# A change to a kernel

A Trainium2 kernel in raw Bass for eight cores. Each change is traced through the code before it is run; then its result is given, and at the end why.

## The inputs

From the reference program:

~~~python
D_MODEL = 1024
BATCH = 8
SEQ = 2048
DEPTH = 1
DEC_BATCH = 128
DEC_SEQ = 1
PAST_LEN = 16384
PAGE_SIZE = 128
MIX_WIDTH = D_MODEL
POOL_WINDOWS = (2, 4, 8, 16)
POOL_GROUPS = len(POOL_WINDOWS)
POOL_WIDTH = MIX_WIDTH // 2
POOL_GC = POOL_WIDTH // POOL_GROUPS
POOL_HIST = max(POOL_WINDOWS) - 1
CONV_WIDTH = MIX_WIDTH - POOL_WIDTH
CONV_HEADS = 8
CONV_K = 3
IN_COLS = POOL_WIDTH + 3 * CONV_WIDTH
D_FF = 2816
PLE_DIM = 256
EPS = 1e-6
kernel_name = "hybrid_pool_shortconv_convffn_step"
def setup_inputs(seed: int = 0) -> dict:
    key = jax.random.key(seed)
    ks = iter(jax.random.split(key, 32))
    f32 = jnp.float32
    nrm = lambda shape, s=1.0: (jax.random.normal(next(ks), shape, f32) * s)
    gain = lambda shape: 1.0 + 0.05 * jax.random.normal(next(ks), shape, f32)
    return {
        "x_prompt": nrm((BATCH, SEQ, D_MODEL)),
        "x_sample": nrm((DEC_BATCH, DEC_SEQ, D_MODEL)),
        "state_pool": nrm((DEPTH, DEC_BATCH, POOL_HIST, POOL_WIDTH)),
        "state_conv": nrm((DEPTH, DEC_BATCH, CONV_K - 1, CONV_WIDTH)),
        "state_ffn": nrm((DEPTH, DEC_BATCH, CONV_K - 1, 2 * D_FF)),
        "p_prompt": nrm((DEPTH, BATCH, SEQ, PLE_DIM)),
        "p_sample": nrm((DEPTH, DEC_BATCH, DEC_SEQ, PLE_DIM)),
        "g_mix": gain((DEPTH, D_MODEL)),
        "w_in": nrm((DEPTH, D_MODEL, IN_COLS), D_MODEL ** -0.5),
        "w_pool": nrm((DEPTH, POOL_GROUPS, POOL_GC, POOL_GC), POOL_GC ** -0.5),
        "pool_scale": gain((DEPTH, POOL_WIDTH)),
        "conv_w": nrm((DEPTH, CONV_K, CONV_WIDTH), CONV_K ** -0.5),
        "conv_b": nrm((DEPTH, CONV_WIDTH), 0.02),
        "w_out": nrm((DEPTH, MIX_WIDTH, D_MODEL), MIX_WIDTH ** -0.5),
        "g_ffn": gain((DEPTH, D_MODEL)),
        "w_up": nrm((DEPTH, D_MODEL, 2 * D_FF), D_MODEL ** -0.5),
        "ffn_conv_w": nrm((DEPTH, CONV_K, 2 * D_FF), CONV_K ** -0.5),
        "ffn_conv_b": nrm((DEPTH, 2 * D_FF), 0.02),
        "w_down": nrm((DEPTH, D_FF, D_MODEL), D_FF ** -0.5),
        "g_ple": gain((DEPTH, D_MODEL)),
        "w_ple_gate": nrm((DEPTH, D_MODEL, D_MODEL), D_MODEL ** -0.5),
        "w_ple_proj": nrm((DEPTH, PLE_DIM, D_MODEL), PLE_DIM ** -0.5),
        "g_final": gain((D_MODEL,)),
    }
~~~

## The kernel

This version passes the check below. Parts that the changes do not touch are left out, as marked.

~~~python
import numpy as np
from contextlib import ExitStack
import concourse.bass as bass
import concourse.mybir as mybir
from concourse.bass_utils import run_bass_kernel_spmd
F32 = mybir.dt.float32
F32R = mybir.dt.float32r
AF = mybir.ActivationFunctionType
ALU = mybir.AluOpType
NCORES = 8
NPROMPT = 2048
NS = 16
BW = 416
BN = (416, 416, 416, 408, 408)
# ... lines 15 to 17 left out
NPR_LAST = BN[LASTB] - NS
# ... lines 19 to 28 left out
NW = 10
WCOL = 1024
NUNIT = 102
NRS = 5
EPS = 1e-6
GM, GF, GP, GFIN, PSC, CW, CB, FW, FB, NV = 0, 8, 16, 24, 32, 36, 48, 52, 184, 228
# ... lines 35 to 43 left out
    def tick(self, *name):
        self.n += 1
        assert name not in self.at, name
        self.at[name] = self.n
        return 1
# ... lines 49 to 52 left out
class Lane:
# ... lines 54 to 56 left out
    def wait_ge(self, sem, count):
        if self.seen.get(sem.name, 0) < count:
            self.seen[sem.name] = count
            self.e.wait_ge(sem, count)
# ... lines 61 to 67 left out
    first = [(q, S) for S in up_subs(t, 0, 0) for q in range(3)] if pi == 0 else []
    rest = [(j, S) for j in range(3 if pi == 0 else j0, j1) for S in up_subs(t, pi, j)]
    return first + rest
def conv_subs(t, j):
    return SINGLES[t] if t == 1 and j == 3 else SUBS[t]
def pair_of(subs, b):
# ... lines 74 to 83 stand in the diff
FILL = {0: (1, 0, 2), 1: (2, 0, 5)}
FILL_LAST = (1, 0, 1)
PROJ_ORDER = (0, 1, 2, 4, 5, 6, 3, 7)
X4S = (4, 5, 6, 7)
GSQ = (0, 1, 2, 3, 6, 7, 0, 1)
# ... lines 89 to 100 left out
    return kind in ("ffn", "ple") and b not in (2, LASTB)
# ... lines 102 to 111 left out
class Homes:
    def __init__(self):
        self.bank, self.bank_before = {}, {}
        self.scr, self.scr_before = {}, {}
        self.root, self.root_before = {}, {}
        self.had = {}
        self.next = {"ps": 0, "scr": 0, "rs": 0}
# ... lines 119 to 121 left out
    def take_banks(self, n, *name):
        for i in list(self.cool):
            self.cool[i] -= n
            if self.cool[i] <= 0:
                del self.cool[i]
        p = self.next["ps"]
        for _ in range(16):
            if n == 2 and p % 2:
                p = (p + 1) % 8
            if not any((p + i) in self.held or (p + i) in self.cool for i in range(n)):
                break
            p = (p + 1) % 8
        else:
            raise AssertionError("banks")
        self.next["ps"] = (p + n) % 8
        self.bank[name] = p
        self.bank_before[name] = tuple(self.had.get(("ps", p + i)) for i in range(n))
        for i in range(n):
            self.had["ps", p + i] = name
        return p
    def hold_stat(self, *name):
        for c in (7, 6, 5, 4):
            if c not in self.held:
                self.held.add(c)
                self.bank[("st",) + name] = c
                self.bank_before[("st",) + name] = (self.had.get(("ps", c)),)
# ... lines 148 to 180 left out
    def walk(self):
        self.hold_stat("mix", 0)
        self.rest_stat("mix", 0)
        for t in range(2):
# ... lines 185 to 225 left out
            for bi, b in enumerate(TILES[t]):
# ... lines 227 to 230 left out
    def walk_u_weighed(self):
        for g in range(4):
            self.take_scr("row", (0, 1), g, keep=True)
        for b in TILES[0]:
            if b:
                self.hold_stat("mix", b)
            for g in range(4):
                self.take_banks(1, "u", b, g)
# ... lines 239 to 241 left out
    def walk_u(self, t):
        for bi, b in enumerate(TILES[t]):
            for g in range(4):
                self.take_scr("row", (b,), g, keep=True)
            for g in range(4):
                self.take_banks(1, "u", b, g)
# ... lines 248 to 261 left out
    def walk_conv(self, t):
# ... lines 263 to 279 left out
        for j in range(4):
            for si, S in enumerate(conv_subs(t, j)):
                nf = FILL_LAST if t == 1 and j == 3 else FILL[t]
                self.take_banks(len(S), "cg", j, S)
                self.take_scr("cg", j, S)
                self.take_banks(len(S), "hv", j, S)
# ... lines 286 to 293 stand in the diff
                        self.cool[p + i] = 8
                fill(nf[2])
        for _ in more:
            pass
    def walk_proj(self, t, kind, b):
        blks = TILES[t]
        bi = blks.index(b)
        norm = "ffn" if kind == "po" else "ple"
        if kind == "po" and b == LASTB:
# ... lines 303 to 308 stand in the diff
            if bi and oc == 3:
                self.rest_stat(norm, blks[bi - 1])
# ... lines 311 to 320 stand in the diff
        for oc in range(8):
            self.take_banks(1, "gt", b, oc)
            if bi == 0 and oc == 0 and t == 0:
                self.take_root("mix", 4)
                self.rest_stat("mix", 4)
            self.take_banks(1, "gp", b, oc)
            self.take_scr("gt", b, oc)
# ... lines 328 to 339 left out
def build_pass(found):
    nc = bass.Bass("TRN2", target_bir_lowering=False, dynamic_dma_scratch_size=2048)
    homes = Homes()
    PE, ACT, DVE, POOL = (Tally(found and found[i]) for i in range(4))
    def din(name, shape):
        return nc.dram_tensor(name, shape, F32, kind="ExternalInput").ap()
    def dout(name, shape):
        return nc.dram_tensor(name, shape, F32, kind="ExternalOutput").ap()
    xT = din("xT", [NBLK, 128, 8, BW])
    pT = din("pT", [NBLK, 128, 2, BW]).bitcast(F32R)
    vec_d = din("vec", [128, NV])
    spn_d = din("sp_need", [128, 416])
    sp_d = din("sp_in", [128, 15, 64])
    sc_d = din("sc_in", [128, 2, 64])
# ... lines 354 to 359 stand in the diff
    f_out_d = dout("f_out", [128, 44, 18])
    nps_d = dout("nps", [128, 14, 64])
    ncs_d = dout("ncs", [128, 64])
    nfs_d = dout("nfs", [128, 704])
    unit_cols = [8] * 4 + [8] * 12 + [8] * 8
# ... lines 365 to 367 left out
    assert len(unit_cols) == NUNIT
# ... lines 369 to 375 left out
    with es:
        def sb(name, shape, dt=F32):
            return es.enter_context(nc.sbuf_tensor(name, shape, dt))
# ... lines 379 to 382 left out
        WS = sb("WS", [128, NW, WCOL], F32R)
        RS = sb("RS", [128, NRS, BW])
        WP = sb("WP", [128, 4, 128], F32R)
# ... lines 386 to 394 left out
        INVC = sb("INVC", [128, 4, 16])
        UOUT = sb("UOUT", [128, 4, 31])
        COUT = sb("COUT", [128, 4, 18])
        FOUT = sb("FOUT", [128, 44, 18])
        PS = es.enter_context(nc.psum_tensor("PS", [128, 8, 512], F32))
# ... lines 400 to 407 stand in the diff
        y_out = [sem("y_out%d" % b) for b in range(LASTB)]
        y_last = [sem("y_last%d" % q) for q in range(4)]
        RAW = R[:, RSLOT[3], :, :].rearrange("p k c -> p (k c)")
        U2 = RAW[:, 0:4 * ROWW].rearrange("p (g c) -> p g c", g=4)
        X4 = SCR[:, 4:8, :, :].rearrange("p s b c -> p (s b) c")
        def vcol(c):
            return VEC[:, c:c + 1]
        def r_at(b, k):
            return R[:, RSLOT[b], k, 0:BN[b]]
        def r_wide(S, k):
            return R[:, RSLOT[S[0]]:RSLOT[S[0]] + len(S), k, 0:BN[S[0]]]
        def h_at(b, k, halo=0):
            return H[:, k, HBASE[b] - halo:HBASE[b] + BN[b]]
        def g_at(b, k):
            o = GSLOT[b] * BW
            return GB[:, k, o:o + BN[b]]
        def g_wide(S, k):
            o = GSLOT[S[0]] * BW
            return GB[:, k, o:o + len(S) * BW].rearrange("p (b c) -> p b c", b=len(S))[:, :, 0:BN[S[0]]]
        def scr(i, S, a=0, z=None):
            z = BN[S[0]] if z is None else z
            return SCR[:, i, 0:len(S), 16 + a:16 + z]
        def psv(bank, S, a=0, z=None):
            z = BN[S[0]] if z is None else z
            return PS[:, bank:bank + len(S), a:z]
        def row(S, g, a, z, bi=0, nb=1):
            if S == (2,):
                return U2[:, g:g + 1, 16 + a:16 + z]
            return SCR[:, homes.scr["row", S, g], bi:bi + nb, 16 + a:16 + z]
        def sq_at(kind, b, k):
            if (kind, b) in FOLDED:
                return place_at(kind, b, PLACE[k])
            if kind == "fin":
                o = GSLOT[b] * BW
                return GB[:, GSQ[k], o:o + BN[b]]
            return h_at(b, k)
        def place_at(kind, b, p):
            if (kind, b) == ("mix", 3):
                o = p // 2 * BW
                return GB[:, 6 + p % 2, o:o + BN[b]]
            o = (0 if kind == "mix" else GSLOT[b]) * BW
            return GB[:, GPLACE[p], o:o + BN[b]]
        def norm_in(kind, b, k):
            if (kind, b) == ("mix", 4):
                return X4[:, k, 0:BN[4]]
            return r_at(b, k)
        def root_at(kind, b):
            if (kind, b) in homes.root:
                return RS[:, homes.root[kind, b], 0:BN[b]]
            return PS[:, homes.bank["st", kind, b], 0:BN[b]]
        def stat_at(kind, b):
            return PS[:, homes.bank["st", kind, b], 0:BN[b]]
# ... lines 460 to 469 left out
        def w_at(u, nk):
            return WS[:, u % NW, 0:nk * 128].rearrange("p (k o) -> p k o", k=nk)
        def pe_program(e):
            w = Lane(e)
            ones_taken = {}
            def unit(t, u):
                i = t * NUNIT + u
                w.wait_ge(w_landed[i % NW], 16 * (i // NW + 1))
                return i
            def bank_free(name, i=0):
# ... lines 480 to 486 stand in the diff
                elif old[0] == "st":
                    w.wait_ge(dve_done, DVE("ap", *old[1:], 7))
                else:
                    w.wait_ge(dve_done, DVE(*old))
            def side_by_side(groups, b, nk, rhs, ready, halo=0, order=None, after=None, late=0):
                order = order or tuple(range(nk))
                early, half = groups[:len(groups) - late], nk // 2
                steps = [(i, early) for i in range(half)] + [(i, groups[-late:]) for i in range(half if late else 0)]
                for i, now in steps + [(i, groups) for i in range(half, nk)]:
                    k = order[i]
                    for name, S, u in now:
                        lhs = w_at(u, nk)
                        for bi, c in enumerate(S):
                            if i == 0:
                                bank_free(name, bi)
                            ready(c, k)
                            ins = e.matmul(PS[:, homes.bank[name] + bi, 0:BN[c] + halo], lhs[:, k, :], rhs(c, k),
                                           start=i == 0, stop=i == nk - 1)
                        if i == nk - 1:
                            ins.then_inc(pe_done, PE.tick(*name))
                            PE.also("unit", u)
                    if after and i in after:
                        after[i]()
            def group(name, S, u, nk, rhs, ready, halo=0, mid=None):
                lhs = w_at(u, nk)
                for bi, c in enumerate(S):
                    bank_free(name, bi)
                    for k in range(nk):
                        ready(c, k)
                        ins = e.matmul(PS[:, homes.bank[name] + bi, 0:BN[c] + halo], lhs[:, k, :], rhs(c, k),
                                       start=k == 0, stop=k == nk - 1)
                        if bi == len(S) - 1 and k == nk - 1:
                            ins.then_inc(pe_done, PE.tick(*name))
                            PE.also("unit", u)
                    if bi == 0 and mid:
                        mid()
            def ones(kind, b, n=8):
                todo = terms(kind, b)
                i = ones_taken.get((kind, b), 0)
                for what, m in todo[i:i + n]:
                    if i == 0:
                        bank_free(("st", kind, b))
# ... lines 529 to 542 left out
                    e.matmul(stat_at(kind, b), ONES[:, :], rhs, start=i == 0,
                             stop=i == len(todo) - 1).then_inc(pe_done, PE.tick("one", kind, b, i))
                    i += 1
                    if i == len(todo):
                        PE.also("stat", kind, b)
# ... lines 548 to 550 left out
            def h_ready(kind, halo=None):
                def ready(c, k):
# ... lines 553 to 555 left out
                return ready
# ... lines 557 to 561 left out
            def u_weighed_stage():
                us = [unit(0, 0)]
                for g in range(4):
                    if g:
                        us.append(unit(0, g))
                    group(("u", 0, g), (0,), us[g], 8, g_at, weighed_ready)
                side_by_side([(("u", 1, g), (1,), us[g]) for g in range(4)], 1, 8, g_at, weighed_ready)
                side_by_side([(("u", 2, g), (2,), us[g]) for g in (0, 1)], 2, 8, g_at, weighed_ready,
                             after={3: lambda: ones("mix", 1)})
                side_by_side([(("u", 2, g), (2,), us[g]) for g in (2, 3)], 2, 8, g_at, weighed_ready)
            def u_stage(t):
                ready = h_ready("mix", "hsm")
                for b in TILES[t]:
# ... lines 575 to 588 stand in the diff
                    for si, S in enumerate(conv_subs(t, j)):
                        u = 4 + 3 * j
# ... lines 591 to 598 stand in the diff
                    ones("ffn", b)
                    if t == 1:
                        ones("fin", 2)
                return ready_sums
# ... lines 603 to 622 stand in the diff
                    for q in range(2):
                        u = UP0[pi] + 2 * (j - PARTS[pi][0]) + q
                        first = pi == 0 and n == 0 and q == 0
                        group(("up", q, j, S), S, unit(t, u), 8, h_rhs(2), ready, halo=2,
                              mid=(lambda: ones("ffn", TILES[t][-1])) if first else None)
            def g_ready(t, pi):
                def ready(c, k):
                    j = PARTS[pi][0] + k
                    w.wait_ge(pool_done, POOL("g", j, pair_of(up_subs(t, pi, j), c)))
                return ready
            def down_stage(t, pi):
                ready = g_ready(t, pi)
                nk = PARTS[pi][1] - PARTS[pi][0]
                for gi, ocs in enumerate(down_groups(t)):
                    for S in SUBS[t]:
                        if gi == 0:
                            side_by_side([(("dn", pi, oc, S), S, unit(t, DN0[pi] + oc)) for oc in ocs], S, nk, g_at,
                                         ready, late=(0, 1)[t])
                        else:
                            for oc in ocs:
                                group(("dn", pi, oc, S), S, unit(t, DN0[pi] + oc), nk, g_at, ready)
                    if t == 0 and pi == 1 and gi == 2:
                        ones("mix", 3)
            def last_down_stage(t):
                ready = g_ready(t, 2)
                blks = TILES[t]
                for bi, b in enumerate(blks):
                    side_by_side([(("pd", b, oc), (b,), unit(t, DN0[2] + oc)) for oc in range(4)], b, 8, g_at, ready,
                                 after={3: lambda: ones("ple", blks[bi - 1])} if bi else None)
                    for oc in range(8):
                        if oc >= 4:
                            group(("pd", b, oc), (b,), unit(t, DN0[2] + oc), 8, g_at, ready)
                        if oc > 5 and not chained("ple", b):
                            ones("ple", b, 1)
            def gate_stage(t):
                ready = h_ready("ple")
                blks = TILES[t]
                for bi, b in enumerate(blks):
                    for oc in range(8):
                        u = GT0 + 5 * (oc // 4)
                        group(("gt", b, oc), (b,), unit(t, u + (0, 1, 3, 4)[oc % 4]), 8, h_rhs(0), ready)
# ... lines 664 to 667 left out
                        i = unit(t, u + 2)
                        wp = WS[:, i % NW, 0:1024].rearrange("p (k o) -> p k o", k=2)
                        c0 = (oc % 4) * 128
                        bank_free(("gp", b, oc))
                        w.wait_ge(act_done, ACT("half", b))
                        for k in range(2):
                            ins = e.matmul(PS[:, homes.bank["gp", b, oc], 0:BN[b]], wp[:, k, c0:c0 + 128],
                                           g_at(b, 4 + k), start=k == 0, stop=k == 1)
                        ins.then_inc(pe_done, PE.tick("gp", b, oc))
                        PE.also("unit", i)
# ... lines 678 to 698 left out
        def act_program(e):
            w = Lane(e)
            def scr_free(*name):
# ... lines 702 to 704 left out
                if old[0] in ("row", "sum0", "sum1"):
                    w.wait_ge(dve_done, DVE("sum_end", *old[1:]))
# ... lines 707 to 722 left out
            def square(kind, b, k):
# ... lines 724 to 727 left out
                elif kind == "ffn":
                    w.wait_ge(dve_done, DVE("po", b, k))
# ... lines 730 to 740 left out
                elif k >= 6 and kind == "fin":
                    if b != LASTB and k == 7:
                        w.wait_ge(dve_done, DVE("pair", kind, b, 0))
                    else:
                        w.wait_ge(pe_done, PE("one", kind, b, k - 6))
                e.activation(out=sq_at(kind, b, k), in_=norm_in(kind, b, k),
                             func=AF.Square).then_inc(act_done, ACT.tick("sq", kind, b, k))
            def close(kind, b, func=AF.Ln):
                w.wait_ge(pe_done, PE("stat", kind, b))
                e.activation(out=root_at(kind, b), in_=stat_at(kind, b), func=func, bias=EPSV[:, 0:1],
                             scale=1.0 / 1024.0).then_inc(act_done, ACT.tick("close", kind, b))
# ... lines 752 to 759 left out
            def root(kind, b):
                w.wait_ge(act_done, ACT("close", kind, b))
                e.activation(out=root_at(kind, b), in_=root_at(kind, b), func=AF.Exp,
                             scale=-0.5).then_inc(act_done, ACT.tick("root", kind, b))
# ... lines 764 to 766 left out
            def rows(b, gs):
                S, bi, halo = ((0, 1), b, 0) if b < 2 else ((b,), 0, 0 if b == 2 else 16)
                for g in gs:
                    w.wait_ge(pe_done, PE("u", b, g))
                    if b > 2:
                        scr_free("row", S, g)
                    bk = homes.bank["u", b, g]
                    e.activation(out=row(S, g, -halo, BN[b], bi), in_=PS[:, bk:bk + 1, 0:halo + BN[b]],
                                 func=AF.Copy).then_inc(act_done, ACT.tick("u", b, g))
            def weighed(b, ks):
                w.wait_ge(vec_landed, 16)
                for k in ks:
                    w.wait_ge(x_landed[X_PIECE[b][k]], 16)
                    e.activation(out=g_at(b, k), in_=r_at(b, k), func=AF.Identity,
                                 scale=vcol(GM + k)).then_inc(act_done, ACT.tick("weighed", b, k))
# ... lines 782 to 784 left out
            def close_twice(b):
                w.wait_ge(pe_done, PE("stat", "mix", b))
                e.activation(out=root_at("rows", b), in_=stat_at("mix", b), func=AF.Ln, bias=EPSV[:, 0:1],
                             scale=1.0 / 1024.0).then_inc(act_done, ACT.tick("close", "mix", b))
                w.wait_ge(act_done, ACT("close", "mix", b))
                for name, out in (("mix", stat_at("mix", b)), ("rows", root_at("rows", b))):
                    e.activation(out=out, in_=root_at("rows", b), func=AF.Exp,
                                 scale=-0.5).then_inc(act_done, ACT.tick("root", name, b))
# ... lines 793 to 802 left out
                rows(2, range(4))
                close_twice(2)
            def u_stage(t):
                for b in TILES[t]:
                    rows(b, range(4))
# ... lines 808 to 818 stand in the diff
                        n = BN[S[0]]
                        CG, CV = homes.scr["cg", j, S], homes.scr["cv", j, S]
                        scr_free("cg", j, S)
                        w.wait_ge(pe_done, PE("cg", j, S))
                        e.activation(out=scr(CG, S, -2), in_=psv(homes.bank["cg", j, S], S, 0, n + 2),
                                     func=AF.Copy).then_inc(act_done, ACT.tick("cg", j, S))
                        scr_free("cv", j, S)
                        w.wait_ge(vec_landed, 16)
# ... lines 827 to 834 stand in the diff
                    if bi:
# ... lines 836 to 845 stand in the diff
                for j, S in up_order(t, pi):
                    n = BN[S[0]]
                    for q in range(2):
                        c = j + 22 * q
                        bk, A = homes.bank["up", q, j, S], homes.scr["up", q, j, S]
                        scr_free("up", q, j, S)
                        w.wait_ge(pe_done, PE("up", q, j, S))
                        if LASTB in S:
                            e.activation(out=FOUT[:, c, :], in_=PS[:, bk + S.index(LASTB), NPR_LAST:n + 2],
                                         func=AF.Copy).then_inc(act_done, ACT.tick("fout", c))
                        e.activation(out=scr(A, S), in_=psv(bk, S, 2, n + 2), func=AF.Identity,
                                     scale=vcol(FW + 88 + c),
                                     bias=vcol(FB + c)).then_inc(act_done, ACT.tick("up", q, j, S))
                    A = homes.scr["up", 0, j, S]
                    w.wait_ge(dve_done, DVE("up", 0, j, S))
                    e.activation(out=scr(A, S), in_=scr(A, S), func=AF.Silu).then_inc(act_done, ACT.tick("silu", j, S))
            def half(b):
                v = GB[:, 4:6, GSLOT[b] * BW:GSLOT[b] * BW + BN[b]]
                w.wait_ge(p_landed[b], 16)
                e.activation(out=v, in_=v, func=AF.Copy, scale=0.5).then_inc(act_done, ACT.tick("half", b))
            def last_down_stage(t):
                blks = TILES[t]
                load_ln(0)
                for bi, b in enumerate(blks):
                    if bi:
                        close("ple", blks[bi - 1])
                    for oc in range(8):
# ... lines 873 to 877 left out
                        if bi == len(blks) - 1 and oc == 4:
                            half(blks[0])
            def gate_stage(t):
                blks = TILES[t]
                for bi, b in enumerate(blks):
                    for oc in range(8):
# ... lines 884 to 887 left out
                        scr_free("gt", b, oc)
                        w.wait_ge(pe_done, PE("gt", b, oc))
                        e.activation(out=scr(homes.scr["gt", b, oc], (b,)), in_=psv(homes.bank["gt", b, oc], (b,)),
                                     func=AF.Tanh, scale=0.5).then_inc(act_done, ACT.tick("gt", b, oc))
# ... lines 892 to 895 left out
                        if oc == 6 and b != blks[-1]:
                            half(blks[bi + 1])
                        if bi and oc == 0:
                            square("fin", blks[bi - 1], 7)
                        if bi and t == 0 and oc == 2:
                            close("fin", blks[bi - 1], AF.Identity)
# ... lines 902 to 921 left out
        def dve_program(e):
            w = Lane(e)
            def scr_free(*name):
# ... lines 925 to 927 left out
                if old[0] in ("row", "sum0", "sum1"):
                    w.wait_ge(dve_done, DVE("sum_end", *old[1:]))
# ... lines 930 to 950 left out
            def apply(kind, b, k):
                w.wait_ge(vec_landed, 16)
                w.wait_ge(act_done, ACT("root", kind, b))
                if kind == "mix" and b > 2:
                    w.wait_ge(pe_done, PE("gt", b - 3, 7))
# ... lines 956 to 1009 left out
            def weighed(b, ks):
                w.wait_ge(vec_landed, 16)
# ... lines 1012 to 1045 left out
            def conv_stage(t):
# ... lines 1047 to 1050 left out
                for j in range(4):
                    for S in conv_subs(t, j):
# ... lines 1053 to 1055 left out
                        w.wait_ge(act_done, ACT("cg", j, S))
                        w.wait_ge(pe_done, PE("hv", j, S))
# ... lines 1058 to 1076 left out
                        w.wait_ge(pe_done, PE("bg", j, S))
# ... lines 1078 to 1082 left out
            def add_r(*name):
                kind, b, oc = name
                w.wait_ge(pe_done, PE(*name))
# ... lines 1086 to 1127 left out
            def state_bases():
# ... lines 1129 to 1134 left out
                w.wait_ge(state_landed, 48)
# ... lines 1136 to 1158 left out
            def down_stage(t, pi):
                for gi, ocs in enumerate(down_groups(t)):
                    for S in SUBS[t]:
                        for oc in ocs:
                            w.wait_ge(pe_done, PE("dn", pi, oc, S))
# ... lines 1164 to 1172 left out
            def gate_stage(t):
                blks = TILES[t]
                for bi, b in enumerate(blks):
# ... lines 1176 to 1190 left out
                    for oc in range(8):
                        T = homes.scr["gt", b, oc]
                        w.wait_ge(act_done, ACT("gt", b, oc))
                        w.wait_ge(pe_done, PE("gp", b, oc))
                        e.scalar_tensor_tensor(out=scr(T, (b,)), in0=scr(T, (b,)), scalar=1.0,
                                               in1=psv(homes.bank["gp", b, oc], (b,)), op0=ALU.add,
# ... lines 1197 to 1199 left out
                        if (b, oc) == (LASTB, 7):
                            w.wait_ge(dve_done, DVE("gp", b, oc))
                            e.tensor_tensor(out=r_at(b, oc), in0=SCR[:, T, 0, 16:16 + BN[b]], in1=r_at(b, oc),
# ... lines 1203 to 1214 left out
            for t in range(2):
# ... lines 1216 to 1218 left out
                proj_stage(t, "po", "ffn")
# ... lines 1220 to 1226 left out
        def pool_program(e):
            w = Lane(e)
            sent = [0]
            def weights(n):
                for _ in range(n):
                    i = sent[0]
                    if i == NUNIT * len(TILES):
# ... lines 1234 to 1242 stand in the diff
                    if (p, q) in ADD_SQ:
                        w.wait_ge(act_done, ACT("sq", kind, b, ADD_SQ[p, q]))
                    for before in ADD_AFTER.get((p, q), ()):
                        if kind == "fin" and before in DVE_ADDS:
                            w.wait_ge(dve_done, DVE("pair", kind, b, DVE_ADDS.index(before)))
# ... lines 1248 to 1251 left out
            def conv_stage(t):
# ... lines 1253 to 1255 left out
                def some(n):
                    for _ in range(n):
# ... lines 1258 to 1264 left out
                        if left[g] == 0:
                            S = (LASTB,)
                            w.wait_ge(act_done, ACT("u", LASTB, g))
                            e.tensor_copy(out=UOUT[:, g, :], in_=row(S, g, NPR_LAST - 15, BN[LASTB])[:, 0, :]
                                          ).then_inc(pool_done, POOL.tick("uout", g))
                for j in range(4):
                    for S in conv_subs(t, j):
                        nf = FILL_LAST if t == 1 and j == 3 else FILL[t]
                        some(nf[0])
                        if LASTB in S:
                            o = 16 + NPR_LAST
                            w.wait_ge(dve_done, DVE("hv", j, S))
                            e.tensor_copy(out=COUT[:, j, :],
                                          in_=SCR[:, homes.scr["cg", j, S], S.index(LASTB), o - 2:16 + BN[LASTB]]
# ... lines 1279 to 1281 left out
            def pairs_stage(t, kind):
                blks = TILES[t]
                for bi, b in enumerate(blks):
# ... lines 1285 to 1291 left out
                    for oc in range(8):
# ... lines 1293 to 1303 left out
                        if t == 0 and kind == "ple":
                            fold("mix", 4, *{(1, 5): ((0, 1),),
                                             (2, 3): ((4, 5), (1, 3))}.get((bi, oc), ()))
                        if bi == len(blks) - 1 and oc > 3:
                            weights(1)
                    if kind == "ple":
                        o = GSLOT[b] * BW
                        w.wait_ge(pe_done, PE("pd", b, 7))
                        e.dma_start(out=GB[:, 4:6, o:o + BW], in_=pT[b]).then_inc(p_landed[b], 16)
            def up_stage(t, pi):
                order = up_order(t, pi)
# ... lines 1315 to 1326 left out
            def gate_stage(t):
                blks = TILES[t]
                for bi, b in enumerate(blks):
                    for oc in range(8):
                        if (b, oc) != (LASTB, 7):
                            w.wait_ge(dve_done, DVE("gp", b, oc))
                            e.tensor_tensor(out=r_at(b, oc), in0=SCR[:, homes.scr["gt", b, oc], 0, 16:16 + BN[b]],
                                            in1=r_at(b, oc), op=ALU.add).then_inc(pool_done, POOL.tick("r", b, oc))
                        if t == 0 and bi == 1 and oc == 0:
                            w.wait_ge(pe_done, PE("gt", 0, 7))
# ... lines 1337 to 1358 left out
            e.dma_start(out=VEC[:, :], in_=vec_d).then_inc(vec_landed, 16)
# ... lines 1360 to 1362 left out
            s0 = homes.scr["row", (0, 1), 0]
            assert all(homes.scr["row", (0, 1), g] == s0 + g for g in range(4))
            e.memset(SCR[:, s0:s0 + 4, 0, 0:16], 0.0).then_inc(pool_done, POOL.tick("history", 0))
            for g, wdw in enumerate(POOL_W):
# ... lines 1367 to 1376 left out
            e.dma_start(out=WP[:, :, :], in_=w_pool_d).then_inc(wp_landed, 16)
# ... lines 1378 to 1385 left out
            for t in range(2):
# ... lines 1387 to 1392 left out
                if t == 1:
                    w.wait_ge(pool_done, POOL("hsf_kept"))
                    w.wait_ge(pe_done, PE("bg", 3, (4,)))
# ... lines 1396 to 1398 left out
                for pi in range(3):
                    up_stage(t, pi)
                    if pi < 2:
                        for gi, ocs in enumerate(down_groups(t)):
# ... lines 1403 to 1407 left out
        def sp_program(e):
# ... lines 1409 to 1413 left out
            w.wait_ge(w_landed[0], 16)
# ... lines 1415 to 1419 left out
            for g in range(4):
                w.wait_ge(dve_done, DVE("sum_end", (2,), g))
            e.dma_start(out=RAW[:, 0:416], in_=spn_d).then_inc(state_landed, 16)
            e.dma_start(out=RAW[:, 416:544], in_=sc_d.rearrange("p a b -> p (a b)")).then_inc(state_landed, 16)
            e.dma_start(out=RAW[:, 544:1952], in_=sf_d.rearrange("p a b -> p (a b)")).then_inc(state_landed, 16)
# ... lines 1425 to 1430 stand in the diff
                _, q, j, S = homes.scr_before["x4", s]
                w.wait_ge(pool_done, POOL("g", j, S))
            e.dma_start(out=X4[:, :, 0:BW], in_=xT[4]).then_inc(x_landed[10], 16)
            w.wait_ge(dve_done, DVE("ap", "fin", 0, 7))
            e.dma_start(out=yT[0], in_=R[:, RSLOT[0], :, :]).then_inc(y_out[0], 16)
# ... lines 1436 to 1441 left out
            e.dma_start(out=u_out_d, in_=UOUT[:, :, :]).then_inc(side_out, 16)
            w.wait_ge(pool_done, POOL("cout", 3))
            e.dma_start(out=c_out_d, in_=COUT[:, :, :]).then_inc(side_out, 16)
            w.wait_ge(act_done, ACT("fout", 43))
            e.dma_start(out=f_out_d, in_=FOUT[:, :, :]).then_inc(side_out, 16)
            w.wait_ge(dve_done, DVE("ap", "fin", 3, 7))
            e.dma_start(out=yT[3], in_=R[:, RSLOT[3], :, :]).then_inc(y_out[3], 16)
            for q, (k0, k1) in enumerate(((0, 3), (3, 5), (5, 7), (7, 8))):
# ... lines 1450 to 1452 left out
            w.wait_ge(side_out, 96)
# ... lines 1454 to 1471 left out
    return nc, [c.at for c in (PE, ACT, DVE, POOL)]
def _pack_vec(inp):
    v = np.zeros((128, NV), np.float32)
    v[:, GM:GM + 8] = inp["g_mix"][0].reshape(8, 128).T
    v[:, GF:GF + 8] = inp["g_ffn"][0].reshape(8, 128).T
    v[:, GP:GP + 8] = inp["g_ple"][0].reshape(8, 128).T
    v[:, GFIN:GFIN + 8] = inp["g_final"].reshape(8, 128).T
    v[:, PSC:PSC + 4] = inp["pool_scale"][0].reshape(4, 128).T
    for k in range(3):
        v[:, CW + 4 * k:CW + 4 * k + 4] = inp["conv_w"][0][k].reshape(4, 128).T
        v[:, FW + 44 * k:FW + 44 * k + 44] = inp["ffn_conv_w"][0][k].reshape(44, 128).T
    v[:, CB:CB + 4] = inp["conv_b"][0].reshape(4, 128).T
    v[:, FB:FB + 44] = inp["ffn_conv_b"][0].reshape(44, 128).T
    return v
def _pack_weights(inp):
    out = np.zeros((NUNIT, 128, WCOL), np.float32)
    pos = [0]
    def put(rows, cols):
        nk = rows.shape[0] // 128
        m = rows[:, cols].reshape(nk, 128, -1).transpose(1, 0, 2).reshape(128, -1)
        out[pos[0], :, 0:m.shape[1]] = m
        pos[0] += 1
    def rng(*starts):
        return np.concatenate([np.arange(s, s + 128) for s in starts])
    w_in = inp["w_in"][0]
# ... lines 1497 to 1501 left out
    for oc in range(8):
        put(inp["w_out"][0], rng(128 * oc))
    for (j0, j1) in PARTS:
        for j in range(j0, j1):
            put(inp["w_up"][0], rng(128 * j))
            put(inp["w_up"][0], rng(2816 + 128 * j))
        for oc in range(8):
            put(inp["w_down"][0][128 * j0:128 * j1], rng(128 * oc))
    for q in range(2):
        for oc in (4 * q, 4 * q + 1):
            put(inp["w_ple_gate"][0], rng(128 * oc))
        put(inp["w_ple_proj"][0], np.arange(512 * q, 512 * q + 512))
        for oc in (4 * q + 2, 4 * q + 3):
            put(inp["w_ple_gate"][0], rng(128 * oc))
    assert pos[0] == NUNIT
    return out
def _blocks(a, nk):
    out = np.zeros((NBLK, 128, nk, BW), np.float32)
    for b in range(NBLK):
        out[b, :, :, 0:BN[b]] = a[:, BO[b]:BO[b] + BN[b]].reshape(nk, 128, BN[b]).transpose(1, 0, 2)
    return out
def kernel(**inp):
    inp = {k: np.asarray(v) for k, v in inp.items()}
    f = np.float32
# ... lines 1526 to 1532 stand in the diff
        sl = slice(NS * b, NS * b + NS)
        x = np.concatenate([inp["x_prompt"][b].T, inp["x_sample"][sl, 0].T], axis=1)
        p = np.concatenate([inp["p_prompt"][0, b].T, inp["p_sample"][0, sl, 0].T], axis=1)
        spv = inp["state_pool"][0, sl].reshape(NS, 15, 4, 128).transpose(3, 1, 2, 0)
        scv = inp["state_conv"][0, sl].reshape(NS, 2, 4, 128).transpose(3, 1, 2, 0)
        sfv = inp["state_ffn"][0, sl].reshape(NS, 2, 44, 128).transpose(3, 1, 2, 0)
        need = np.concatenate([spv[:, 15 - POOL_ROWS[g]:15, g, :] for g in range(4)], axis=1)
        m = dict(shared)
        m.update({
            "xT": _blocks(x, 8), "pT": _blocks(p, 2),
            "sp_need": np.ascontiguousarray(need.reshape(128, 416), f),
            "sp_in": np.ascontiguousarray(spv.reshape(128, 15, 64), f),
            "sc_in": np.ascontiguousarray(scv.reshape(128, 2, 64), f),
            "sf_in": np.ascontiguousarray(sfv.reshape(128, 2, 704), f),
# ... lines 1547 to 1551 left out
    y_prompt = np.empty((8, NPROMPT, 1024), f)
    y_sample = np.empty((128, 1, 1024), f)
    npp = np.empty((1, 8, 15, 512), f)
    ncp = np.empty((1, 8, 2, 512), f)
    nfp = np.empty((1, 8, 2, 5632), f)
    nps = np.empty((1, 128, 15, 512), f)
    ncs = np.empty((1, 128, 2, 512), f)
    nfs = np.empty((1, 128, 2, 5632), f)
    for b in range(NCORES):
        o = outs[b]
        sl = slice(NS * b, NS * b + NS)
        y = np.concatenate([o["yT"][q][:, :, 0:BN[q]].transpose(1, 0, 2).reshape(1024, BN[q])
# ... lines 1564 to 1577 left out
~~~

## The check

Each version is built for the chip and then run in the instruction-level simulator with its race detector on. The run must end, and the outputs must be finite and agree with the reference within bounds. A version can fail by a data race, a semaphore race, a deadlock, NaN or inf, wrong values, a read of memory that it has not written, or a refusal by the build. The simulator fills memory that was never written with NaN and refuses most reads of bytes that still belong to an earlier tile. The race detector takes semaphore waits and drains, with what follows from them, as order. Queue order serves between TensorE's matmuls and transposes, except in the row-tile case below; on another engine it does not order a compute instruction's write after an earlier compute instruction's read, whatever the distance. It also counts as data races, when nothing orders them, two engines on one PSUM bank and 32-partition quadrant, reads included; two matmuls from different row tiles of one tiling mode into one bank and quadrant; and two Pool instructions in which different Q7 cores both read or both write the same 16 partitions, the cores being counted from each operand's start partition. A wait on an engine's compute instruction covers its earlier compute instructions. Most reads of SBUF or PSUM bytes last written under another tensor's name are refused, padding included.

## Change 1, to the kernel above

~~~diff
--- before.py
+++ after.py
@@ -74,10 +74,6 @@
     return next(S for S in subs if b in S)
 def down_groups(t):
     return ((0, 1), (2, 3), (4, 5), (6, 7)) if t == 0 else ((0, 1, 2), (3, 4), (5, 6), (7,))
-PROJ_AT = ({(1, 0): (((0, 1), 0),), (1, 1): (((0, 1), 1),), (2, 0): (((2,), 0),), (2, 1): (((2,), 1),),
-            (3, 0): (((0, 1), 2),), (3, 1): (((0, 1), 3),)},
-           {(0, 0): (((3,), 0), ((3,), 1)), (1, 0): (((3,), 2),), (2, 0): (((3,), 3),)})
-PROJ_LEFT = ((((2,), 2), ((2,), 3)), tuple(((4,), g) for g in range(4)))
 SUMS_FIRST = (((0, 1), 0),)
 SUMS = ((((0, 1), 1), ((2,), 0), ((0, 1), 2), ((2,), 1), ((0, 1), 3), ((2,), 2), ((2,), 3)),
         tuple(((4,), g) for g in range(4)))
@@ -286,8 +282,9 @@
                 fill(nf[0])
                 self.take_scr("cv", j, S)
                 fill(nf[1])
-                for S_, g in PROJ_AT[t].get((j, si), ()):
-                    self.take_banks(len(S_), "pm", S_, g)
+                if t == 0 and (j, si) == (3, 0):
+                    for g in range(4):
+                        self.take_banks(1, "wm", 0, g)
                 p = self.take_banks(len(S), "bg", j, S)
                 if j == 3 and S[0] > 2:
                     for i in range(len(S)):
@@ -303,6 +300,9 @@
             self.hold_stat("fin", 2)
         for oc in range(4):
             self.take_banks(1, kind, b, oc)
+        if kind == "po" and b == 0:
+            for g in range(4):
+                self.take_banks(1, "wm", 1, g)
         for oc in range(8):
             if oc >= 4:
                 self.take_banks(1, kind, b, oc)
@@ -311,10 +311,6 @@
                 if kind == "po" and b == LASTB:
                     self.take_root("fin", 2)
                     self.rest_stat("fin", 2)
-            if not bi and kind == "po":
-                for i, (S, g) in enumerate(PROJ_LEFT[t]):
-                    if 8 - len(PROJ_LEFT[t]) + i - 1 == oc:
-                        self.take_banks(len(S), "pm", S, g)
     def walk_gate(self, t, bi, b):
         if b != 2:
             self.hold_stat("fin", b)
@@ -354,6 +350,7 @@
     sf_d = din("sf_in", [128, 2, 704])
     wst_d = din("wst", [NUNIT, 128, WCOL]).bitcast(F32R)
     w_pool_d = din("w_pool", [128, 4, 128]).bitcast(F32R)
+    wm_d = nc.dram_tensor("wm", [8, 128, WCOL], F32).ap().bitcast(F32R)
     yT = dout("yT", [NBLK, 128, 8, BW])
     u_out_d = dout("u_out", [128, 4, 31])
     c_out_d = dout("c_out", [128, 4, 18])
@@ -400,8 +397,8 @@
         def sem(name):
             return es.enter_context(nc.semaphore(name))
         pe_done, act_done, dve_done, pool_done = (sem(n + "_done") for n in ("pe", "act", "dve", "pool"))
-        vec_landed, wp_landed, state_landed, side_out = (
-            sem(n) for n in ("vec_landed", "wp_landed", "state_landed", "side_out"))
+        vec_landed, wp_landed, state_landed, side_out, wm_stored = (
+            sem(n) for n in ("vec_landed", "wp_landed", "state_landed", "side_out", "wm_stored"))
         x_landed = [sem("x_landed%d" % i) for i in range(12)]
         p_landed = [sem("p_landed%d" % b) for b in range(NBLK)]
         w_landed = [sem("w_landed%d" % i) for i in range(NW)]
@@ -480,7 +477,7 @@
                 old = homes.bank_before[name][i]
                 if old is None:
                     return
-                if old[0] in ("u", "cg", "pm", "gt"):
+                if old[0] in ("u", "cg", "wm", "gt"):
                     w.wait_ge(act_done, ACT(*old))
                 elif old[0] == "st" and old[1:] in homes.root:
                     w.wait_ge(act_done, ACT("close", *old[1:]))
@@ -575,14 +572,13 @@
                     for gs in ((0, 1), (2, 3)):
                         us = [unit(t, g) for g in gs]
                         side_by_side([(("u", b, g), (b,), u) for g, u in zip(gs, us)], b, 8, h_rhs(16), ready, halo=16)
-            def pool_projection(S, g):
-                name = ("pm", S, g)
-                w.wait_ge(wp_landed, 16)
-                for bi, c in enumerate(S):
-                    bank_free(name, bi)
-                    w.wait_ge(dve_done, DVE("sum_end", S, g))
-                    ins = e.matmul(PS[:, homes.bank[name] + bi, 0:BN[c]], WP[:, g, :], g_at(c, g), start=True, stop=True)
-                ins.then_inc(pe_done, PE.tick(*name))
+            def merged(half):
+                slot = [unit(0, 16 + 4 * half + q) for q in range(4)][0] % NW
+                for g in range(4):
+                    bank_free(("wm", half, g))
+                    w.wait_ge(act_done, ACT("wp", g))
+                    e.matmul(PS[:, homes.bank["wm", half, g], :], WP[:, g, :], WS[:, slot:slot + 4, g * 128:(g + 1) * 128],
+                             start=True, stop=True).then_inc(pe_done, PE.tick("wm", half, g))
             def conv_stage(t):
                 ready = h_ready("mix", ("halo", None)[t])
                 for j in range(4):
@@ -591,8 +587,8 @@
                         group(("cg", j, S), S, unit(t, u), 8, h_rhs(2), ready, halo=2,
                               mid=(lambda: ones("mix", 2)) if (j, S) == (0, (0, 1)) else None)
                         group(("hv", j, S), S, unit(t, u + 1), 8, h_rhs(2), ready, halo=2)
-                        for S_, g in PROJ_AT[t].get((j, si), ()):
-                            pool_projection(S_, g)
+                        if t == 0 and (j, si) == (3, 0):
+                            merged(0)
                         group(("bg", j, S), S, unit(t, u + 2), 8, h_rhs(0), ready)
             def closing(t, b):
                 def ready_sums():
@@ -603,20 +599,23 @@
             def out_stage(t):
                 def ready(c, k):
                     if k < 4:
-                        w.wait_ge(act_done, ACT("pm", (0, 1) if c < 2 else (c,), k))
+                        w.wait_ge(dve_done, DVE("sum_end", (0, 1) if c < 2 else (c,), k))
                     else:
                         w.wait_ge(dve_done, DVE("bg", k - 4, pair_of(conv_subs(t, k - 4), c)))
+                def out_unit(oc):
+                    if t == 0:
+                        w.wait_ge(act_done, ACT("wm", oc // 4, 3))
+                    return unit(t, 16 + oc)
                 blks = TILES[t]
                 for bi, b in enumerate(blks):
-                    side_by_side([(("po", b, oc), (b,), unit(t, 16 + oc)) for oc in range(4)], b, 8, g_at, ready,
-                                 order=PROJ_ORDER, after={3: closing(t, blks[bi - 1])} if bi else None)
+                    after = {3: closing(t, blks[bi - 1])} if bi else {4: lambda: merged(1)} if t == 0 else None
+                    side_by_side([(("po", b, oc), (b,), out_unit(oc)) for oc in range(4)], b, 8, g_at, ready,
+                                 order=PROJ_ORDER, after=after)
                     for oc in range(8):
                         if oc >= 4:
-                            group(("po", b, oc), (b,), unit(t, 16 + oc), 8, g_at, ready)
+                            group(("po", b, oc), (b,), out_unit(oc), 8, g_at, ready)
                         if oc > 5 and not chained("ffn", b):
                             ones("ffn", b, 1)
-                        if not bi and oc - 7 + len(PROJ_LEFT[t]) in range(len(PROJ_LEFT[t])):
-                            pool_projection(*PROJ_LEFT[t][oc - 7 + len(PROJ_LEFT[t])])
             def up_stage(t, pi):
                 ready = h_ready("ffn", (None, "hsf")[t])
                 for n, (j, S) in enumerate(up_order(t, pi)):
@@ -808,11 +807,19 @@
                     if b == 3:
                         close_copied("fin", 0)
                         close_copied("fin", 1)
-            def pool_projection(S, g):
-                w.wait_ge(pe_done, PE("pm", S, g))
+            def scaled():
+                w.wait_ge(wp_landed, 16)
                 w.wait_ge(vec_landed, 16)
-                e.activation(out=g_wide(S, g), in_=psv(homes.bank["pm", S, g], S), func=AF.Identity,
-                             scale=vcol(PSC + g)).then_inc(act_done, ACT.tick("pm", S, g))
+                for g in range(4):
+                    e.activation(out=WP[:, g, :], in_=WP[:, g, :], func=AF.Identity,
+                                 scale=vcol(PSC + g)).then_inc(act_done, ACT.tick("wp", g))
+            def merged(half):
+                slot = (16 + 4 * half) % NW
+                for g in range(4):
+                    w.wait_ge(pe_done, PE("wm", half, g))
+                    e.activation(out=WS[:, slot:slot + 4, g * 128:(g + 1) * 128],
+                                 in_=PS[:, homes.bank["wm", half, g], :].rearrange("p (q o) -> p q o", q=4),
+                                 func=AF.Copy).then_inc(act_done, ACT.tick("wm", half, g))
             def conv_stage(t):
                 for j in range(4):
                     for si, S in enumerate(conv_subs(t, j)):
@@ -827,8 +834,10 @@
                         w.wait_ge(dve_done, DVE("hv", j, S))
                         e.activation(out=scr(CV, S), in_=scr(CG, S), func=AF.Identity, scale=vcol(CW + 8 + j),
                                      bias=vcol(CB + j)).then_inc(act_done, ACT.tick("cv", j, S))
-                        for S_, g in PROJ_AT[t].get((j, si), ()):
-                            pool_projection(S_, g)
+                        if t == 0 and (j, si) == (0, 0):
+                            scaled()
+                        if t == 0 and (j, si) == (3, 0):
+                            merged(0)
             def out_stage(t):
                 blks = TILES[t]
                 for bi, b in enumerate(blks):
@@ -836,10 +845,10 @@
                         close("ffn", blks[bi - 1])
                     if b == LASTB:
                         close("fin", 2)
+                    if b == 0:
+                        merged(1)
                     for oc in range(8):
                         square("ffn", b, oc)
-                        if not bi and oc - 7 + len(PROJ_LEFT[t]) in range(len(PROJ_LEFT[t])):
-                            pool_projection(*PROJ_LEFT[t][oc - 7 + len(PROJ_LEFT[t])])
             def up_stage(t, pi):
                 if pi == 0:
                     close("ffn", TILES[t][-1])
@@ -1234,9 +1243,15 @@
                         return
                     if i >= NW:
                         w.wait_ge(pe_done, PE("unit", i - NW))
+                    if i - NW in range(16, 24):
+                        w.wait_ge(wm_stored, 128)
                     u, slot = i % NUNIT, i % NW
                     cols = unit_cols[u] * 128
-                    e.dma_start(out=WS[:, slot, 0:cols], in_=wst_d[u, :, 0:cols]).then_inc(w_landed[slot], 16)
+                    src = wst_d[u, :, 0:cols]
+                    if i >= NUNIT and u in range(16, 24):
+                        w.wait_ge(wm_stored, 128)
+                        src = wm_d[u - 16]
+                    e.dma_start(out=WS[:, slot, 0:cols], in_=src).then_inc(w_landed[slot], 16)
                     sent[0] += 1
             def fold(kind, b, *adds):
                 for p, q in adds:
@@ -1425,6 +1440,9 @@
             e.dma_start(out=nfs_d, in_=sf_d[:, 1, :]).then_inc(side_out, 16)
             e.dma_start(out=ncs_d, in_=sc_d[:, 1, :]).then_inc(side_out, 16)
             e.dma_start(out=nps_d, in_=sp_d[:, 1:15, :]).then_inc(side_out, 16)
+            for oc in range(8):
+                w.wait_ge(act_done, ACT("wm", oc // 4, 3))
+                e.dma_start(out=wm_d[oc].bitcast(F32), in_=WS[:, (16 + oc) % NW, :].bitcast(F32)).then_inc(wm_stored, 16)
             w.wait_ge(dve_done, DVE("pools", 3))
             x_in(3, 11)
             for s in X4S:
@@ -1526,7 +1544,7 @@
     shared = {
         "vec": _pack_vec(inp),
         "wst": _pack_weights(inp),
-        "w_pool": np.ascontiguousarray(inp["w_pool"][0].transpose(1, 0, 2), f),
+        "w_pool": np.ascontiguousarray(inp["w_pool"][0].transpose(2, 0, 1), f),
     }
     in_maps = []
     for b in range(NCORES):
~~~

### Trace

1. The hunks in order.
- PROJ_AT and PROJ_LEFT go.
- `walk_conv` takes four one-bank homes `("wm", 0, g)` at t=0, (j, si) = (3, 0).
- `walk_proj` takes four `("wm", 1, g)` for "po", b=0, after the first four "po" banks. The "pm" takes go.
- `wm_d`, a DRAM scratch [8, 128, 1024], and semaphore `wm_stored` are new.
- `bank_free` sends "wm" to an ACT wait.
- PE: `merged(half)` replaces `pool_projection`; `out_stage` reads the sums directly and waits on ACT "wm".
- ACT: `scaled()` rescales WP in place; `merged(half)` copies PSUM back into WS.
- Pool: weights 26..33 wait for `wm_stored` 128; second-tile units 16..23 come from `wm_d`.
- SP: eight stores WS to `wm_d`.
- Host: `w_pool` is packed with transpose (2, 0, 1).

2. Is the algebra right? With (2, 0, 1), WP[o, g, i] = w_pool[g][i][o], so the partition is the output channel o. `scale=vcol(PSC + g)` is per partition, hence per o. As the stationary operand WP gives out[i, n] = sum over o of w_pool[i, o]·scale[o]·w_out[128g+o, n]. The old path computed (sums·w_pool)·scale and then w_out, which is the same linear map. This closes.

3. Are the slots contiguous? Half 0 uses units 16..19, slots 6, 7, 8, 9. Half 1 uses 20..23, slots 0..3. `WS[:, slot:slot + 4, g * 128:(g + 1) * 128]` is chunk k=g of four output columns, 4 × 128 = 512 moving columns and one 2 KiB bank of output. ACT computes the same slot by `(16 + 4 * half) % NW`, 6 and 0. `unit_cols` gives 8 for units 0..23, so all 1024 columns are loaded. This closes.

4. Who writes WP before its read? The DMA sets `wp_landed`, `scaled` waits 16 and ticks ("wp", g), and the PE waits `ACT("wp", g)`. The elementwise in-place write is one instruction per g on disjoint columns. `vec_landed` is waited. This closes.

5. Can ACT's write to WS race? Before it, ACT waits `PE("wm", half, g)`, which follows the `w_landed` waits made in `unit`. The later "po" reads pass `w.wait_ge(act_done, ACT("wm", oc // 4, 3))`, and a wait covers ACT's earlier ones. No "po" matmul of oc 0..3 starts before half 0 is finished, nor of oc 4..7 before half 1. This closes.

6. Store and reload. SP waits `ACT("wm", oc // 4, 3)`, then eight increments of 16 give 128. Pool waits 128 before loads 26..33 overwrite the stored slots, and again before i = 118..125 read `wm_d`. Only the full total is waited for, so partial DMA counts cannot satisfy it. The store bitcasts both sides to F32, so there is no cast on SP's queue; the load casts like dtypes from Pool, which the Trainium skill allows there. This closes.

7. Do the units land in time? Units 16..19 need units 6..9 finished, which conv j=0 and j=1 read; merged(0) runs in j=3. Units 20..23 need 10..13, finished by the end of conv. Pool's own issue points are left out, so no finding rests on them.

8. Banks in conv (3, 0): cg 2, hv 2, then wm 4, bg 2. If a bank is held, a wm home falls on this step's cg or hv bank. Its wait is on ACT "cg" or DVE "hv", both fed by PE groups already issued, and ACT reaches merged(0) after "cv". bg then waits ACT "wm". No cycle here.

9. Banks in out stage, b=0. The walk takes po 0, 1, 2, 3 and then wm 0, 1, 2, 3: eight one-bank homes in a row. `take_banks` moves cyclically and skips `self.held`. PSUM has eight banks, so the eight are distinct only if none is skipped as held or cooling. Is anything held?

10. `walk_proj` has at oc 3 of the next block `self.rest_stat(norm, blks[bi - 1])`, so the stat bank of ("ffn", 0) is held by then. All lines of `walk_proj` are visible and none holds `norm, b`, so the hold is made in a caller, among left-out lines of `walk`. The unchained block (b=2) issues `ones("ffn", b, 1)` inside its own block, so its bank must exist before that block ends. A uniform hold before each `walk_proj` call fits this, and both `walk_gate` and `walk_u_weighed` hold at the start of a block. The exact line is left out.

11. With one bank held, seven remain: po 0..3 take four, wm 0..2 take three, and wm 3 returns to the bank of ("po", 0, 0). `bank_before` then names ("po", 0, 0), and `bank_free` falls to `w.wait_ge(dve_done, DVE(*old))`.

12. When does the PE meet that wait? `after = ... {4: lambda: merged(1)}`, and `side_by_side` calls `after[i]()` after step i=4. The four "po" groups finish only at i == nk - 1 = 7, where `ins.then_inc(pe_done, PE.tick(*name))` stands. DVE's `add_r` begins with `w.wait_ge(pe_done, PE(*name))`. So the PE would wait at step 4 for DVE's ("po", 0, 0), which waits for the PE's own step 7, further down the same in-order queue. That is a closed cycle on every schedule. With more banks held, wm 2 meets it as well.

13. Does any other line break the cycle? `out_unit` and `unit` add waits only. ACT at `merged(1)` waits PE "wm" and feeds nothing back to the bank. Were no bank held, the eight homes would be distinct and wm 3 would wait only on conv-time owners, which are served.

14. Remaining places. `ready` for k < 4 waits DVE "sum_end", the same wait the removed matmul carried; the sums stay in GB and no ACT rewrite is due. SP's new waits on ACT "wm" come after the state loads, so `state_landed` is still met. Ticks "wm" and "wp" are unique, since both run at t == 0 only.

15. Weighing: algebra, slots, DRAM order and operands close. The open fault is bank pressure in `merged(1)`, placed between the start and the end of four open "po" groups. If the ffn statistic is held from the start of block 0, as the printed release suggests, the PE stalls for ever. That hold is inferred, so a pass remains possible; its riskiest access would then be ACT's write into WS, closed by `ACT("wm", oc // 4, 3)`. The forecast is a deadlock.

Verdict before the run: it deadlocks (chance of passing: 36 in 100).

### Result

The version deadlocked.

~~~text
DeadlockException: Deadlock detected!
simulate(): machine quiescent with 5 timeline(s) still parked — deadlock:
  Core 0: PE waits for DVE, DVE waits for PE.
  Core 0: PE is stuck at I-591 (EventSemaphore, just before kernel.py:580): dve_done (Sem102) is 120 and must be >= 121. DVE I-6260 (TensorTensor, kernel.py:1099) would add 1, but comes 1 instruction after I-6259, where DVE is stuck; 720 more instructions would add to it.
  Core 0: DVE is stuck at I-6259 (EventSemaphore, just before kernel.py:1099): pe_done (Sem100) is 65 and must be >= 67. PE I-592 (Matmult, kernel.py:580) would add 1, but comes 1 instruction after I-591, where PE is stuck; 443 more instructions would add to it.
  Core 0: PL is stuck at I-7719 (EventSemaphore, just before kernel.py:1311): act_done (Sem101) is 71 and must be >= 74. ACT I-5044 (Activation, kernel.py:820) would add 1, but comes 1 instruction after I-5043, where ACT is stuck; 498 more instructions would add to it.
  Core 0: SP is stuck at I-8534 (EventSemaphore, just before kernel.py:1445): act_done (Sem101) is 71 and must be >= 72. ACT I-5044 (Activation, kernel.py:820) would add 1, but comes 1 instruction after I-5043, where ACT is stuck; 498 more instructions would add to it.
  Core 0: ACT is stuck at I-5043 (EventSemaphore, just before kernel.py:820): pe_done (Sem100) is 65 and must be >= 66. PE I-592 (Matmult, kernel.py:580) would add 1, but comes 1 instruction after I-591, where PE is stuck; 443 more instructions would add to it.
~~~

## Trying a fix

Steps 10 to 12 found it. PE waits in `merged(1)` for `dve_done` 121, `add_r` of ("po", 0, 0). DVE waits for `pe_done` 67; the fourth "wm" matmul gives 66, the first "po" group 67. The four merging homes must be taken and filled before any "po" group opens.

~~~diff
--- before.py
+++ after.py
@@ -299,9 +299,9 @@
         if kind == "po" and b == LASTB:
             self.hold_stat("fin", 2)
-        for oc in range(4):
-            self.take_banks(1, kind, b, oc)
         if kind == "po" and b == 0:
             for g in range(4):
                 self.take_banks(1, "wm", 1, g)
+        for oc in range(4):
+            self.take_banks(1, kind, b, oc)
         for oc in range(8):
             if oc >= 4:
@@ -609,5 +609,7 @@
                 blks = TILES[t]
                 for bi, b in enumerate(blks):
-                    after = {3: closing(t, blks[bi - 1])} if bi else {4: lambda: merged(1)} if t == 0 else None
+                    if t == 0 and bi == 0:
+                        merged(1)
+                    after = {3: closing(t, blks[bi - 1])} if bi else None
                     side_by_side([(("po", b, oc), (b,), out_unit(oc)) for oc in range(4)], b, 8, g_at, ready,
                                  order=PROJ_ORDER, after=after)
~~~

With one bank held, ("po", 0, 3) now follows ("wm", 1, 0) and waits only for an ACT copy fed by a finished matmul. Units 20 to 23 landed before any "po" tick in the failed run, so asking for them earlier needs nothing new from Pool. The "wm" banks wait on conv owners already issued. What remains is a fault behind the deadlock: the stores and reload through `wm_d`, left-out waits around the sums, or rounding of the merged weights. Chance of passing: 77 in 100.

The patched version passed the check.

The pass confirms the cause. The patch cures the fault and keeps the whole change; it was not run on a chip. It gives up running the first `side_by_side` steps before the second merge. With one bank skipped, each hunk alone would deadlock by the code, though neither was tested alone. "must be taken and filled before any "po" group opens" is too strong: no merge may wait for a reader of an open group. No other printed place needs mending.

## Why change 1 failed

The rule, from `bank_free`: a PSUM home may be rewritten only after its previous owner's reader, and that wait stands in the PE's own stream. So between the first and last step of open groups, no matmul may take a bank whose reader waits for one of those groups.

In the kernel before the change, the left-over "pm" takes of block 0 came at oc 5 and 6, after the four side-by-side groups had ended.

A chip would hang too: the Trainium skill's hang-debugging page lists unsatisfiable semaphore waits as a cause.

The trace in hindsight. The forecast of a deadlock was right, and steps 9 to 12 decided it. Step 10's hold rested on a left-out line. The result settles the count: exactly one skipped bank puts wm 3, and not wm 2, on the bank of `("po", 0, 0)`. That the ffn statistic holds it remains likely.

Step 8 is false in "bg then waits ACT "wm"". With no bank or one bank held, cg and hv take four banks, wm takes the next four free in turn, and the pair rule puts bg on the cg pair (none held) or the hv pair (one held). So bg waits for ACT "cg" or DVE "hv", assuming the left-out `fill` takes no banks. Its "No cycle here" stands: the run got past that stage.

Step 7 left Pool's issue points open. The first run reached half 1, so units 20..23 had landed before any "po" group ended, and the patched version could ask for them at the start of block 0.

To carry over. When a change inserts matmuls between the first and last step of open accumulation groups, count all eight PSUM banks including the held statistic bank, and check that no inserted matmul's bank waits for the reader of a group still open on the same PE queue.
